# A change to a kernel

A Trainium2 kernel in raw Bass. Each change is traced through the code before it is run; then its result is given, and at the end why.

## The inputs

From the reference program:

~~~python
D_MODEL = 1024
BATCH = 1
SEQ = 2048
DEPTH = 1
DEC_BATCH = 8
DEC_SEQ = 4
PAST_LEN = 4096
PAGE_SIZE = 128
HEAD_DIM = 64
A_HEADS = 4
A_KV_HEADS = 2
A_WINDOW = 128
B_HEADS = 6
B_PATTERNS = ((128, 1), (512, 4), (2048, 16))
B_WINDOW_MAX = 2048
C_HEADS = 6
DECAY_LORA = 64
AAA_LORA = 64
GATE_LORA = 128
D_FF = 4 * D_MODEL
Q_BLOCK = 128
RMS_EPS = 1e-5
GN_EPS = 64e-5
A_Q = A_HEADS * HEAD_DIM
A_KV = A_KV_HEADS * HEAD_DIM
B_W = B_HEADS * HEAD_DIM
C_W = C_HEADS * HEAD_DIM
C_PROJ = 3 * C_W + DECAY_LORA + AAA_LORA + GATE_LORA
IN_COLS = A_Q + 2 * A_KV + 3 * B_W + C_PROJ
MIX_W = A_Q + B_W + C_W
IN_SPLITS = (A_Q, A_Q + A_KV, A_Q + 2 * A_KV, A_Q + 2 * A_KV + B_W,
             A_Q + 2 * A_KV + 2 * B_W, A_Q + 2 * A_KV + 3 * B_W)
C_SPLITS = (C_W, 2 * C_W, 3 * C_W, 3 * C_W + DECAY_LORA, 3 * C_W + DECAY_LORA + AAA_LORA)
kernel_name = 'hybrid_swa_sink_dilated_rwkv7_step'
~~~

The reference program's inputs, by name, type and shape:

~~~text
x_prompt: float32 [1, 2048, 1024]
x_sample: float32 [8, 4, 1024]
cache_a_k: float32 [1, 8, 128, 2, 64]
cache_a_v: float32 [1, 8, 128, 2, 64]
cache_b_k: float32 [1, 8, 2048, 6, 64]
cache_b_v: float32 [1, 8, 2048, 6, 64]
state_c_wkv: float32 [1, 8, 6, 64, 64]
state_c_shift: float32 [1, 8, 1408]
norm1_g: float32 [1, 1024]
norm2_g: float32 [1, 1024]
w_in: float32 [1, 1024, 3072]
w_out: float32 [1, 1024, 1024]
a_sink: float32 [1, 4]
c_mu: float32 [1, 1408]
c_w0: float32 [1, 384]
c_w2: float32 [1, 64, 384]
c_a0: float32 [1, 384]
c_a2: float32 [1, 64, 384]
c_g2: float32 [1, 128, 384]
c_k_k: float32 [1, 384]
c_k_a: float32 [1, 384]
c_r_k: float32 [1, 6, 64]
c_ln_w: float32 [1, 384]
c_ln_b: float32 [1, 384]
mlp_up: float32 [1, 1024, 4096]
mlp_down: float32 [1, 4096, 1024]
final_norm_g: float32 [1024]
~~~

## The kernel

This version passes the check below. Parts that the changes do not touch are left out, as marked.

~~~python
from collections import namedtuple
from contextlib import ExitStack
import numpy as np
import concourse.bass as bass
from concourse import mybir
F32 = mybir.dt.float32
F32R = mybir.dt.float32r
ACT = mybir.ActivationFunctionType
ALU = mybir.AluOpType
AX = mybir.AxisListType
P = 128
D = 1024
KC = D // P
SEQ, NB, NQ = 2048, 8, 4
# ... lines 15 to 47 left out
def keep_busy(pe, out, weights, moving, n):
    for _ in range(n):
        pe.matmul(out, weights, moving, start=True, stop=True)
# ... lines 51 to 54 left out
KH = KC // 2
# ... lines 56 to 67 left out
def project(nc, outer, xT, xtok, g1, ones, ident, w_fm, w_v, projT, vtok):
    with ExitStack() as ctx:
# ... lines 70 to 103 left out
        bank = [s.ps(n_(f"bank{i}"), [P, 512]) for i in range(8)]
# ... lines 105 to 147 left out
        both = lambda c: rows[:, 0:KC * 2 * CHUNKS[c][1]].rearrange("p (k t) -> p k t", k=KC)
        spare = lambda of, at, n, k: of[:, at:at + k * NC].rearrange("p (k t) -> p k t", k=k)[:, :, 0:n]
# ... lines 150 to 160 left out
        def split(ap, parts):
            at = [0]
            for part in parts:
                at.append(at[-1] + part.shape[1])
            return [ap[:, k0:k1, :] for k0, k1 in zip(at, at[1:])]
# ... lines 166 to 168 left out
        def _(sp):
# ... lines 170 to 185 left out
            def load_wa(q):
                if q == 2:
                    sp.wait_ge(v_done, NT)
                elif q >= 3:
# ... lines 190 to 243 left out
        def _(pe):
# ... lines 245 to 301 left out
            keep_busy(pe, bank[7][:, :], w_hi(NPQ - 1, 0)[:, 0, :], hh[:, 0:512], 15)
        @block.scalar
        def _(act):
# ... lines 305 to 334 left out
            def high_a(q):
# ... lines 336 to 338 left out
                elif q >= 2:
# ... lines 340 to 344 left out
            def high_h(c, i):
# ... lines 346 to 352 left out
                elif j >= T1:
# ... lines 354 to 371 left out
            for t in range(NT):
# ... lines 373 to 382 left out
                for i in {10: [0], 11: [1], 12: [2, 3], 13: [4], 14: [5], 15: [6]}.get(t, []):
# ... lines 384 to 403 left out
        def _(dve):
# ... lines 405 to 457 left out
            def sums(q, first=0, last=4):
                a21, a11, a12, a22 = (wslot(wa[q % 3][0], i) for i in range(4))
                s1, s2, s3, s4 = (wslot(ws[q % 2][0], i) for i in range(4))
                if first == 0:
# ... lines 462 to 464 left out
                    elif q >= 2:
# ... lines 466 to 515 left out
            for t in range(NT):
# ... lines 517 to 527 left out
                for k in {7: [0, 1, 2], 8: [3, 4, 5], 9: [6, 7]}.get(t, []):
                    norm(0, k)
                for i in {10: [0, 1], 11: [2, 3]}.get(t, []):
                    mix(0, i)
                for i in {11: [0], 12: [1], 13: [2, 3], 14: [4], 15: [5], 16: [6]}.get(t, []):
                    low_h(0, i)
            for q in range(NPQ):
# ... lines 535 to 542 left out
                elif q:
# ... lines 544 to 550 left out
                if c + 1 < len(CHUNKS):
                    for k in {2: [0, 1, 2], 3: [3, 4, 5], 4: [6, 7]}.get(i, []):
# ... lines 553 to 584 left out
def prompt_attention(nc, outer, projT, vtok, mask_w, mask_0, sinks, ident, mixT, shared):
# ... lines 586 to 603 left out
    with ExitStack() as ctx:
# ... lines 605 to 735 left out
        def _(pool):
# ... lines 737 to 749 left out
            def fill(n):
                pool.wait_ge(inverted, n + 1)
                if n >= DW:
                    pool.wait_ge(spread, (n - DW) // 2 + 1)
                pool.tensor_scalar(diag[:, n % DW, :], idt[:, :], rec[:, n % 8:n % 8 + 1], None,
                                   ALU.mult).then_inc(diagonal, 1)
# ... lines 756 to 758 left out
            for m in range(NM):
                u, t = tiles[m]
                for h in range(2):
                    fill(2 * m + h)
# ... lines 763 to 765 left out
        def _(pe):
            def score(m):
# ... lines 768 to 775 left out
                elif t == (NCL if u == 0 else 0):
# ... lines 777 to 799 left out
            def turn(m, i):
                u, t = tiles[m]
                at = turn_before[m] + i
# ... lines 803 to 805 left out
                if at >= 2:
                    if at % 2 == 0:
                        pe.wait_ge(v_copied, by_dve(at - 1))
                    else:
                        pe.wait_ge(s_copied, by_act(at - 1))
# ... lines 811 to 813 left out
                for h in heads:
                    for c in chunks:
                        n = 2 * m + h
                        tr = pe.transpose(tbank[at % 2][:, j, :], prob[n % PW][:, 1 + c * P:1 + (c + 1) * P], idt[:, :])
                        j += 1
                tr.then_inc(turned, 1)
            def copied(at):
                if at % 2 == 0:
                    pe.wait_ge(v_copied, by_dve(at + 1))
                else:
                    pe.wait_ge(s_copied, by_act(at + 1))
# ... lines 825 to 860 left out
            keep_busy(pe, tbank[0][:, 0, :], diag[:, 0, :], diag[:, 0, :], 12)
# ... lines 862 to 876 left out
            keep_busy(pe, tbank[0][:, 0, :], idt[:, :], idt[:, :], 12)
        def turn_copy(m, i, engine):
            u, t = tiles[m]
            at = turn_before[m] + i
# ... lines 881 to 883 left out
            engine.wait_ge(turned, at + 1)
            if kind == "near":
                if m >= NPN:
                    engine.wait_ge(near_used, m - NPN + 1)
                return (ptn[:, m % NPN, :, 0:nn, :],
                        tbank[at % 2][:, 0:2 * nn, :].rearrange("p (h j) q -> p h j q", h=2))
            if t % NCL == 0 and sup >= 2:
                wait_super(engine, sup - 2)
            if nh == 1:
                return (ptf[sup % 2][:, heads[0], 0:f, :, t % NCL, :],
                        tbank[at % 2][:, 0:f, :].rearrange("p j (g i) -> p j g i", g=NCL))
            if f == 1:
                return (ptf[sup % 2][:, :, 0, :, t % NCL, :],
                        tbank[at % 2][:, 0:2, :].rearrange("p h (g i) -> p h g i", g=NCL))
            return (ptf[sup % 2][:, :, 0:f, :, t % NCL, :],
                    tbank[at % 2][:, 0:2 * f, :].rearrange("p (h j) (g i) -> p h j g i", h=2, g=NCL))
        @block.scalar
        def _(act):
# ... lines 902 to 912 left out
            def copy_turn(m, i):
                at = turn_before[m] + i
                if at % 2 == 0:
# ... lines 916 to 935 left out
        def _(dve):
# ... lines 937 to 970 left out
            def copy_turn(m, i):
                at = turn_before[m] + i
                if at % 2:
# ... lines 974 to 1018 left out
    both = np.arange(2 * P)[None, :]
# ... lines 1020 to 1045 left out
class SampleAttention:
# ... lines 1047 to 1068 left out
        self.bank = s.ps("p3_bank", [P, 512])
# ... lines 1070 to 1131 left out
    def tensor(self, pe, slot):
        strip = lambda j: slice(STRIP * j, STRIP * (j + 1))
        def turn(chunks):
            for at, c0, w in chunks:
                tr = pe.transpose(self.bank[0:w, P * at:P * (at + 1)], self.row[:, c0:c0 + w], self.idt[:, :])
# ... lines 1137 to 1194 left out
    def scores_step(self, pe, n, job, i):
# ... lines 1196 to 1200 left out
        elif n:
# ... lines 1202 to 1338 left out
    mb = np.concatenate([offset_b(2048 + qn - sample_order()[None, :NKC])] + [own(g, offset_b(qn - qk)) for g in range(2)], 1)
    ma = np.concatenate([offset_a(A_WIN + qn - np.arange(A_WIN)[None, :])] + [own(g, offset_a(qn - qk)) for g in range(2)], 1)
    mb[head >= 6], ma[head >= 4] = 0.0, 0.0
    return mb.astype(np.float32), ma.astype(np.float32)
NP3 = 3
NZ = 11
GN_EPS = 64e-5
DECAY = float(np.exp(-0.5))
class Steps:
    def __init__(self, sem):
        self.sem, self.number, self.count, self.rehearse = sem, {}, 0, True
    def done(self, instruction, name, seg):
        self.count += 1
        if self.rehearse:
            self.number[name, seg] = self.count
        else:
            assert self.number[name, seg] == self.count, (name, seg)
            instruction.then_inc(self.sem, 1)
    def wait(self, eng, name, seg):
        if not isinstance(eng, Rehearsal) and (name, seg) in self.number:
            eng.wait_ge(self.sem, self.number[name, seg])
class Rehearsal:
    def __getattr__(self, name):
        return lambda *a, **k: self
def rwkv(nc, outer, tag, sample, src, shared, early, mixT, col0, state_out, side=None, ahead=None, stale=None):
    nb, nq = (NB, NQ) if sample else (1, 256)
    W = nb * nq
    C = NS if sample else 64
    nseg = 1 if sample else SEQ // W
    nch = W // C
    nc_ = 1 if sample else 2
    ngr = nch // nc_
    U = nc_ * NP3
    levels = [2] if sample else [2, 4, 8, 16, 32]
    parts = [slice(0, C), slice(HD, HD + C)] if sample else [slice(0, P)]
    half = lambda h: slice(HD * h, HD * h + HD)
    rows = lambda h: slice(HD * h, HD * h + C)
    with ExitStack() as ctx:
        s = Scope(nc, ctx, outer)
        n_ = lambda x: f"{tag}_{x}"
        z = s.sb(n_("z"), [P, NZ, nb, nq + 1]) if sample else shared.z
        th = s.sb(n_("th"), [P, W])
        sg = s.sb(n_("sg"), [P, W])
        big = lambda x: s.sb(n_(x), [P, NP3, W])
        several = lambda x, n: [big(f"{x}{i}") for i in range(n)]
        NPAR = 1 if sample else 2
        lw, av, kk, tA, tB, cs, Dp, Di, kp, yc = map(
            big, ("lw", "av", "kk", "tA", "tB", "cs", "Dp", "Di", "kp", "yc"))
        De_, be_, ka_, bv_, y_ = (several(x, NPAR) for x in ("De", "be", "ka", "bv", "y"))
        gg_ = several("gg", 1 if sample else 3)
        zs_ = [s.sb(n_(f"zs{i}"), [P, NZ, W]) for i in range(NPAR)]
        ar_ = [s.sb(n_(f"ar{i}"), [P, NP3, nch, 2, C]) for i in range(NPAR)]
        am = s.sb(n_("am"), [P, NP3, NB, C]) if sample else None
        vm = s.sb(n_("vm"), [P, NP3, NB, HD]) if sample else None
        um = s.sb(n_("um"), [P, NP3, NB, HD]) if sample else None
        par, omka, hka, hbias, w2, g2 = shared.par, shared.omka, shared.hka, shared.hbias, shared.w2, shared.g2
        hones, hmean, rko, id64, cc = shared.hones, shared.hmean, shared.rko, shared.id64, shared.cc
        hsum, hback = shared.hsum, shared.hback
        own_ = early if sample else shared
        mAB, mT1, mM1, idU, mL, scm = own_.mAB, own_.mT1, own_.mM1, own_.idU, own_.mL, own_.scm
        sh0, znew, rm = (early.sh0, early.znew, early.rm) if sample else (None, None, None)
        ksum = s.sb(n_("ksum"), [96, W])
        vsum = s.sb(n_("vsum"), [96, W])
        GA = s.sb(n_("GA"), [P, 2, nc_, NP3, 2, C])
        GB = s.sb(n_("GB"), [P, 2, nc_, NP3, 2, C])
        Tm = s.sb(n_("Tm"), [P, U, C])
        Tt = s.sb(n_("Tt"), [P, 2, U, C])
        Ys = s.sb(n_("Ys"), [P, U, C])
        ML = s.sb(n_("ML"), [P, len(levels), U, C])
        tok = s.sb(n_("tok"), [P, 2, 3, U, HD])
        rh = s.sb(n_("rh"), [P, NP3, HD])
        uu = s.sb(n_("uu"), [P, NP3, HD])
        NS0 = 1 if sample else 2
        S0 = early.S0 if sample else s.sb(n_("S0"), [P, NS0, NP3, nb, HD])
# ... lines 1413 to 1419 stand in the diff
        V = Steps(s.sem(n_("vector_step")))
        S = Steps(s.sem(n_("scalar_step")))
        E = Steps(s.sem(n_("tensor_step")))
        G = Steps(s.sem(n_("pool_step")))
        zeroed = s.sem(n_("zeroed"))
        MU, W0, A0, KK, KA, LNW, LNB, RK = 0, 11, 14, 17, 20, 23, 26, 29
        pv = lambda base, p, sl=slice(0, P): par[sl, base + p:base + p + 1]
        bank = lambda i, n, w: q[i][:, 0:n * w].rearrange("p (u w) -> p u w", u=n)
        packed = lambda i, sl: q[i][sl, 0:U * C].rearrange("p (u w) -> p u w", u=U)
        many = lambda ap, n: ap.unsqueeze(1).broadcast_to([ap.shape[0], n, *ap.shape[1:]])
        y_bank = lambda sl, p, c0, n: q[5][sl, p * C + c0:p * C + c0 + n]
        hops = [] if sample else [(c, k) for c in range(nc_) for k in ("rhs", "u", "y")]
        LL = len(levels)
        PIECES = 10
        last_c = nc_ - 1
        def walk(levels_of, hop, prepare, finish, special, extra):
            for i in range(PIECES + 1):
                prepare(0, i)
            for G_ in range(nseg * ngr + 1):
                seg, g = divmod(G_, ngr)
                before_ = divmod(G_ - 1, ngr)
                left = [(*before_, c, k) for c, k in hops] if G_ else []
                def between(left=left):
                    if left:
                        hop(*left.pop(0))
                def after(l, seg=seg, g=g):
                    i = g * LL + l
                    if i == PIECES - 1 and seg + 1 < nseg:
                        prepare(seg + 1, i)
                    if seg:
                        finish(seg - 1, i)
                    if seg + 1 < nseg:
                        prepare(seg + 1, i if i < PIECES - 1 else PIECES)
                    extra(seg * PIECES + i)
                if seg < nseg:
                    levels_of(seg, g, between, after)
                while left:
                    hop(*left.pop(0))
            special()
            for i in range(PIECES):
# ... lines 1460 to 1465 stand in the diff
                for p, h in some:
# ... lines 1467 to 1472 stand in the diff
                    p, h = queries.pop(0)
# ... lines 1474 to 1479 stand in the diff
                    name, t_, p, h = updates.pop(0)
                    if (p, h) == (0, 0):
                        W_(V, name, 0)
                    rows_by = (vm if name == "vm" else um)[rows(h), p].rearrange("p b v -> p (b v)")
                    mm = e.matmul(q[p][half(h), 0:NB * HD], tok[rows(h), 0, t_, p, :], rows_by,
# ... lines 1485 to 1493 stand in the diff
                    W_(S, "tanh", seg); W_(V, "bv", seg - 1); W_(V, "yn", seg - 3)
                    for p in range(NP3):
                        mm = e.matmul(pb[:, p, :], w2[0:64, p * P:(p + 1) * P], th[0:64, :], start=True, stop=True)
                    E.done(mm, "w_pre", seg)
                if i == 2:
                    W_(S, "lw", seg)
                    for p in range(NP3):
                        mm = e.matmul(pb[:, p, :], w2[64:128, p * P:(p + 1) * P], zs[64:128, 9, :], start=True, stop=True)
                    E.done(mm, "a_pre", seg)
                if i == 3:
                    W_(S, "av", seg); W_(G, "sgate", seg)
                    for p in range(NP3):
                        mm = e.matmul(pb[:, p, :], g2[:, p * P:(p + 1) * P], sg[:, :], start=True, stop=True)
                    E.done(mm, "g_pre", seg)
                if i == 4:
                    W_(S, "gg", seg); W_(V, "kk2", seg)
                    for p in range(NP3):
                        mm = e.matmul(pb[32 * p:32 * p + 32, 0, :], hsum[:, :], tB[:, p, :], start=True, stop=True)
                    E.done(mm, "kksum", seg)
                if i == 5 and sample:
                    W_(V, "rho", seg)
                    state_queries(2)
                if i == 7:
                    W_(V, "sinv", seg); W_(S, "sd", seg - 2); W_(V, "yc", seg - 2)
                    for p in range(NP3):
                        mm = e.matmul(pb[:, p, :], hback[:, p, :], ksum[:, :],
                                      start=True, stop=True)
                    E.done(mm, "kback", seg)
                if i == 9:
                    W_(V, "kkn", seg); W_(V, "rkp", seg); W_(V, "yn", seg - 2)
                    for p in range(NP3):
                        mm = e.matmul(pb[:, p, :], rko[:, p, :], tA[:, p, :], start=True, stop=True)
                    E.done(mm, "bonus", seg)
# ... lines 1527 to 1536 stand in the diff
                    for p in range(NP3):
                        mm = e.matmul(pb[:, p, :], hmean[:, :], y_[seg % NPAR][:, p, :], start=True, stop=True)
                    E.done(mm, "mean", seg)
                    update(1)
                if i == 7:
                    W_(S, "ysq", seg); W_(V, "yc", seg)
                    for p in range(NP3):
                        mm = e.matmul(pb[32 * p:32 * p + 32, 0, :], hsum[:, :], tB[:, p, :], start=True, stop=True)
                    E.done(mm, "var", seg)
                    update(1)
                if i == 8:
                    W_(V, "rsd", seg); W_(V, "kkn", seg + 2)
                    for p in range(NP3):
                        mm = e.matmul(pb[:, p, :], hback[:, p, :], vsum[:, :],
                                      start=True, stop=True)
# ... lines 1552 to 1558 stand in the diff
                gc = g * nc_ + c
                pc, ps = previous(gc, seg)
                pg = (seg * ngr + g) % 2
                ar = ar_[seg % NPAR]
                if k == "rhs":
                    W_(V, ("state", pc), ps); W_(S, ("y", pc), ps)
                    if seg == 0 and gc == 0:
                        e.wait_ge(zeroed, 2)
                    for p, h in heads(NP3):
                        o = q[3][rows(h), p * HD:(p + 1) * HD]
                        e.matmul(o, ar[half(h), p, gc, 0, :], S0[half(h), gc % 2, p, 0, :], start=True, stop=False)
# ... lines 1570 to 1581 stand in the diff
                        o = q[4][half(h), p * HD:(p + 1) * HD]
                        e.matmul(o, tok[rows(h), pg, 0, c * NP3 + p, :], uu[rows(h), p, :], start=True, stop=False)
                        mm = e.matmul(o, tok[rows(h), pg, 1, c * NP3 + p, :], tok[rows(h), pg, 2, c * NP3 + p, :],
                                      start=False, stop=True)
                    E.done(mm, ("s", gc), seg)
                    for p, h in heads(NP3):
                        o = q[3][half(h), p * C:(p + 1) * C]
                        e.matmul(o, S0[half(h), gc % 2, p, 0, :], ar[half(h), p, gc, 1, :], start=True, stop=False)
                        e.matmul(o, uu[rows(h), p, :], GA[rows(h), pg, c, p, 1, :], start=False, stop=False)
                        mm = e.matmul(o, tok[rows(h), pg, 2, c * NP3 + p, :], GB[rows(h), pg, c, p, 1, :],
                                      start=False, stop=True)
                    E.done(mm, ("y", gc), seg)
            def levels_of(seg, g, between, after):
                pg = (seg * ngr + g) % 2
                pgr, pse = (g - 1, seg) if g else (ngr - 1, seg - 1)
                ar, be, ka, zs = (x[seg % NPAR] for x in (ar_, be_, ka_, zs_))
                for name in ("rho", "alpha", "beta", "kappa"):
                    W_(V, name, seg)
                for c in range(nc_):
                    gc = g * nc_ + c
                    if c:
                        W_(V, ("gab", gc - 1), seg)
                    else:
                        W_(V, ("tt", pgr, LL - 1), pse); W_(V, ("t", pgr, LL - 2), pse)
                        W_(S, ("ys", pgr, LL - 1), pse)
                    for b, x in ((0, be), (1, ka)):
                        for p, h in heads(NP3):
# ... lines 1609 to 1614 stand in the diff
                                u, gc1 = c1 * NP3 + p, g * nc_ + c1
                                mm = e.matmul(q[2][rows(h), u * C:(u + 1) * C], ar[half(h), p, gc1, 0, :],
                                              be[half(h), p, gc1 * C:(gc1 + 1) * C], start=True, stop=True)
                        E.done(mm, ("m", g), seg)
                if sample:
                    state_queries(1)
                for i, x in enumerate((be, ka, zs)):
                    if i == 0:
                        W_(V, ("T1", g), seg)
                    else:
                        W_(V, ("gab", g * nc_ + last_c), seg)
                    b = (2, 0, 1)[i]
                    for c1 in range(nc_):
                        for p, h in heads(NP3):
                            u = c1 * NP3 + p
# ... lines 1630 to 1635 stand in the diff
                units = [(c * NP3 + p, h) for c in range(nc_) for p, h in heads(NP3)]
                col = lambda u: slice(u * C, (u + 1) * C)
                for l in range(LL):
                    if l:
                        W_(V, ("t", g, l - 1), seg)
                    else:
                        W_(S, ("tok", g, 1), seg); W_(G, ("tt2", g), seg); W_(V, ("T2", g), seg)
                    W_(G, ("ml", g, l), seg)
# ... lines 1644 to 1649 stand in the diff
                        W_(V, ("tt", g, l - 1), seg)
                    if l == 0:
                        W_(S, ("tok", g, 2), seg); W_(S, ("tok", g, 0), seg)
                    if l < LL - 1:
                        for u, h in units:
                            mm = e.matmul(q[1][rows(h), col(u)], Tt[rows(h), pg, u, :], Ys[rows(h), u, :],
                                          start=True, stop=True)
                        E.done(mm, ("dt", g, l), seg)
                    for u, h in units:
# ... lines 1659 to 1664 stand in the diff
                    return
                W_(S, ("tok", 0, 2), 0); W_(V, ("gab", 0), 0)
                state_queries(2)
                state_rows(heads(NP3)[1:])
                for p, h in heads(NP3):
# ... lines 1670 to 1686 stand in the diff
            walk(levels_of, hop, prepare, finish, special, extra)
        def scalar_walk(e):
            W_ = lambda st, name, seg: st.wait(e, name, seg)
            cols_ = lambda ap, c: ap[:, c * NP3:(c + 1) * NP3]
            def prepare(seg, i):
                zs, De, gg = zs_[seg % NPAR], De_[seg % NPAR], gg_[seg % len(gg_)]
                if i == 0:
                    W_(V, "mixed_w", seg); W_(E, "g_pre", seg - 1)
                    S.done(e.activation(th[0:64, :], zs[0:64, 9, :], ACT.Tanh), "tanh", seg)
                    S.done(e.activation(sg[:, :], zs[:, 10, :], ACT.Tanh, scale=0.5), "sgate", seg)
                if i in (2, 3):
                    name, src_, dst, base = ((), (), ("lw", "w_pre", lw, 0), ("av", "a_pre", av, 3))[i]
                    W_(E, src_, seg)
                    if i == 2:
                        W_(V, "cprev", seg - 1)
                    else:
                        W_(V, "beta0", seg - 1)
                    for p in range(NP3):
                        a = e.activation(dst[:, p, :], pb[:, p, :], ACT.Tanh, scale=0.5,
                                         bias=hbias[:, base + p:base + p + 1])
                    S.done(a, name, seg)
                if i == 4:
                    W_(E, "g_pre", seg); W_(V, "out", seg - 3)
                    S.done(e.activation(gg[:, :, :], pb[:, :, :], ACT.Copy), "gg", seg)
                    W_(V, "cprev", seg); W_(V, ("state", nch - 1), seg - 2); W_(V, "kappa", seg - 1)
                    S.done(e.activation(De[:, :, :], cs[:, :, :], ACT.Exp, scale=-DECAY), "De", seg)
                    S.done(e.activation(Dp[:, :, :], lw[:, :, :], ACT.Exp, scale=-DECAY), "Dp", seg)
                    S.done(e.activation(Di[:, :, :], cs[:, :, :], ACT.Exp, scale=DECAY), "Di", seg)
                if i == 5:
                    W_(V, "ssmax", seg)
                    S.done(e.activation(ksum[:, :], ksum[:, :], ACT.Sqrt), "sroot", seg)
                if i in (6, 7, 8, 9) and ahead and not isinstance(e, Rehearsal):
                    for k in (2 * i - 12, 2 * i - 11):
                        ahead.high(e, k)
            def finish(seg, i):
                if i == 6:
                    W_(V, "yc", seg); W_(E, "kksum", seg + 2)
                    S.done(e.activation(tB[:, :, :], yc[:, :, :], ACT.Square), "ysq", seg)
                if i == 7:
                    W_(E, "var", seg); W_(E, "vback", seg - 1)
                    S.done(e.activation(vsum[:, :], pb[0:96, 0, :], ACT.Sqrt, bias=cc[0:96, 0:1], scale=1.0 / HD), "sd", seg)
            def hop(seg, g, c, k):
                gc = g * nc_ + c
                pc, ps = (gc - 1, seg) if gc else (nch - 1, seg - 1)
                W_(E, (k, gc), seg)
                if k == "rhs":
                    W_(E, ("u", pc), ps)
                    S.done(e.activation(rh[:, :, :], bank(3, NP3, HD), ACT.Copy), ("rhs", gc), seg)
                elif k == "u":
                    W_(E, ("y", pc), ps)
                    S.done(e.activation(uu[:, :, :], bank(4, NP3, HD), ACT.Copy), ("u", gc), seg)
                else:
                    W_(V, "yc", seg - 2)
                    S.done(e.activation(y_[seg % NPAR][:, :, gc * C:(gc + 1) * C], bank(3, NP3, C), ACT.Copy), ("y", gc), seg)
            def levels_of(seg, g, between, after):
                pg = (seg * ngr + g) % 2
                pgr, pse = (g - 1, seg) if g else (ngr - 1, seg - 1)
                for i, b in enumerate((2, 0, 1)):
                    W_(E, ("tok", g, i), seg)
                    for sl in parts:
                        a = e.activation(tok[sl, pg, i], q[b][sl, 0:U * HD].rearrange("p (u w) -> p u w", u=U), ACT.Copy)
                    S.done(a, ("tok", g, i), seg)
                for l in range(LL):
                    W_(E, ("yl", g, l), seg); W_(E, ("dtt", *((g, l - 1) if l else (pgr, LL - 1))), seg if l else pse)
                    for sl in parts:
                        a = e.activation(Ys[sl], packed(0, sl), ACT.Copy)
                    S.done(a, ("ys", g, l), seg)
                    between()
                    after(l)
            def special():
                if not sample:
                    return
                W_(E, ("rhs", 0), 0)
# ... lines 1760 to 1768 left out
            def extra(slot):
                if side and not isinstance(e, Rehearsal):
                    side.scalar(e, slot)
            walk(levels_of, hop, prepare, finish, special, extra)
        def vector_walk(e):
# ... lines 1774 to 1776 left out
            def low(k0, k1):
                if ahead and not isinstance(e, Rehearsal):
# ... lines 1779 to 1785 left out
            def prepare(seg, i):
# ... lines 1787 to 1795 left out
                for name, blocks in {0: (("mixed_w", range(9, NZ)),), 1: (("mixed", range(9)),)}.get(i, ()):
# ... lines 1797 to 1824 left out
                if i == 5:
                    W_(E, "kksum", seg); W_(E, "kback", seg - 1)
                    V.done(e.tensor_scalar(ksum[:, :], pb[0:96, 0, :], 1e-24, None, ALU.max), "ssmax", seg)
# ... lines 1828 to 1835 left out
                if i == 7:
                    W_(E, "kback", seg)
                    V.done(e.tensor_tensor(kk[:, :, :], kk[:, :, :], pb[:, :, :], ALU.mult), "kkn", seg)
# ... lines 1839 to 1858 left out
                if i == PIECES:
                    W_(E, "bonus", seg)
                    V.done(e.tensor_tensor(bv[:, :, :], zs[:, 6:9, :], pb[:, :, :], ALU.mult), "bv", seg)
            def finish(seg, i):
                own = lambda name: W_(V, name, seg)
                if i == 6:
# ... lines 1865 to 1867 left out
                    V.done(e.tensor_tensor(yc[:, :, :], y_[seg % NPAR][:, :, :], pb[:, :, :], ALU.subtract), "yc", seg)
# ... lines 1869 to 1871 left out
                if i == 8:
                    W_(E, "vback", seg)
                    V.done(e.tensor_tensor(yc[:, :, :], yc[:, :, :], pb[:, :, :], ALU.mult), "yn", seg)
# ... lines 1875 to 1897 left out
            def levels_of(seg, g, between, after):
                G_ = seg * ngr + g
                pg = G_ % 2
                pgr, pse = (g - 1, seg) if g else (ngr - 1, seg - 1)
                old = divmod(G_ - 2, ngr)
# ... lines 1903 to 1963 left out
            def extra(slot):
                if side and not isinstance(e, Rehearsal):
                    side.vector(e, slot)
            walk(levels_of, hop, prepare, finish, special, extra)
        def pool_walk(e):
            W_ = lambda st, name, seg: st.wait(e, name, seg)
            nothing = lambda *a: None
            def shift(seg):
                if seg < nseg:
# ... lines 1973 to 1977 left out
                    W_(E, "a_pre", seg - 2); W_(S, "sgate", seg - 2); W_(E, ("tok", ngr - 1, 2), seg - 2)
# ... lines 1979 to 1989 left out
                    W_(S, "sgate", seg)
                    G.done(e.tensor_scalar(sg[:, :], sg[:, :], 0.5, 0.5, ALU.mult, ALU.add), "sgate", seg)
                if i == 2:
                    W_(S, "lw", seg)
                    G.done(e.tensor_scalar(lw[:, :, :], lw[:, :, :], 0.5, 0.5, ALU.mult, ALU.add), "lw", seg)
            def levels_of(seg, g, between, after):
                G_ = seg * ngr + g
                pg = G_ % 2
                pgr, pse = (g - 1, seg) if g else (ngr - 1, seg - 1)
                old = divmod(G_ - 2, ngr)
                mt = lambda sl, c: GA[sl, pg, c, :, 0, :]
                part = lambda c: slice(c * NP3, (c + 1) * NP3)
                for c in range(nc_):
                    W_(V, ("gab", g * nc_ + c), seg)
                    if c == 0:
                        W_(E, ("u", old[1] * nc_ + last_c), old[0]); W_(E, ("yl", pgr, 0), pse)
                    for sl in parts:
                        i = e.tensor_tensor(Tt[sl, pg, part(c)], mt(sl, c), many(mM1[sl], NP3), ALU.mult)
                    G.done(i, ("tt1", g, c), seg)
                    for sl in parts:
                        i = e.tensor_tensor(ML[sl, 0, part(c)], mt(sl, c), many(mL[sl, 0], NP3), ALU.mult)
                    if c == last_c:
                        G.done(i, ("ml", g, 0), seg)
                    W_(G, ("tt1", g, c), seg)
                    for sl in parts:
                        i = e.tensor_tensor(Tt[sl, pg, part(c)], Tt[sl, pg, part(c)], many(idU[sl], NP3), ALU.add)
                G.done(i, ("tt2", g), seg)
                for l in range(1, LL):
                    W_(E, ("yl", pgr, l), pse)
                    for sl in parts:
                        for c in range(nc_):
                            i = e.tensor_tensor(ML[sl, l, part(c)], mt(sl, c), many(mL[sl, l], NP3), ALU.mult)
                    G.done(i, ("ml", g, l), seg)
                for l in range(LL):
                    after(l)
            walk(levels_of, nothing, prepare, nothing, nothing, nothing)
        walks = ((tensor_walk, E), (scalar_walk, S), (vector_walk, V), (pool_walk, G))
        for program, steps in walks:
            program(Rehearsal())
        for _, steps in walks:
            steps.rehearse, steps.count = False, 0
        block = ctx.enter_context(nc.Block())
        @block.sync
        def _(sp):
            def store(seg):
                V.wait(sp, "out", seg)
                sp.dma_start(mixT[:, :, col0 + W * seg:col0 + W * (seg + 1)].rearrange("k p t -> p k t"), yc[:, :, :]).then_inc(stored, 16)
            if ahead:
                ahead.load(sp)
            if side:
                side.load_consts(sp)
                side.load_until(sp, 0)
            for seg in range(nseg):
                if seg:
                    V.wait(sp, "carry", seg - 1)
                    sp.dma_start(z[:, :, 0, 1:nq + 1], src[:, :, W * seg:W * (seg + 1)].rearrange("z p t -> p z t")).then_inc(z_in, 16)
                if side and seg:
                    side.load_until(sp, PIECES * (seg - 1) - 1)
                if seg > 2:
                    store(seg - 3)
                if side and seg:
                    side.load_until(sp, PIECES * (seg - 1) + 1)
                if side and seg == nseg - 1:
                    side.load_early(sp)
                    stale.clear(sp)
            for seg in range(max(nseg - 3, 0), nseg):
                if side:
                    side.load_until(sp, PIECES * (seg + 2) - 1)
                store(seg)
            if side:
                side.store(sp)
            V.wait(sp, ("state", nch - 1), nseg - 1)
            sp.dma_start(state_out, S1[:, :, :, :] if sample else S0[:, nch % 2]).then_inc(stored, 16)
            sp.wait_ge(stored, 16 * (nseg + 1))
# ... lines 2064 to 2070 stand in the diff
                pe.wait_ge(zeroed, 1)
            tensor_walk(pe)
        @block.scalar
        def _(act):
            act.wait_ge(c_in, 16 * n_consts)
            act.wait_ge(zeroed, 2 if sample else 1)
            scalar_walk(act)
        @block.vector
        def _(dve):
            dve.wait_ge(c_in, 16 * n_consts)
            if not sample:
                dve.memset(z[:, :, 0, 0:1], 0.0)
                dve.memset(cc[:, 0:1], GN_EPS)
                dve.tensor_scalar(hbias[:, :], par[:, W0:W0 + 6], 0.5, None, ALU.mult)
                dve.tensor_scalar(hka[:, :], par[:, KA:KA + 3], 0.5, None, ALU.mult)
                dve.tensor_scalar(omka[:, :], par[:, KA:KA + 3], -0.5, 1.0, ALU.mult, ALU.add)
                for p in range(NP3):
                    i = dve.tensor_scalar(rko[:, p, :], hones[:, :], pv(RK, p), None, ALU.mult)
                i.then_inc(zeroed, 1)
            if sample:
                dve.memset(tok[:, 0, 2].rearrange("p u w -> p (u w)"), 0.0)
                dve.memset(uu[:, :, :].rearrange("p u w -> p (u w)"), 0.0)
                dve.memset(am[:, :, :, :].rearrange("p a b c -> p (a b c)"), 0.0).then_inc(zeroed, 2)
            else:
                dve.memset(S0[:, 0].rearrange("p a b v -> p (a b v)"), 0.0).then_inc(zeroed, 1)
            vector_walk(dve)
        @block.gpsimd
        def _(pool):
            pool.wait_ge(c_in, 16 * n_consts)
            if not sample:
                pool.wait_ge(zeroed, 1)
            pool_walk(pool)
class RwkvShared:
    def __init__(self, nc, ctx, outer, cst, wts, zc):
        s = Scope(nc, ctx, outer)
        C, W, LL = 64, 256, 5
        self.zc = zc
        self.z = s.sb("cp_z", [P, NZ, 1, W + 1])
        self.par = s.sb("rw_par", [P, 32])
        self.omka = s.sb("rw_omka", [P, NP3])
        self.hka = s.sb("rw_hka", [P, NP3])
        self.hbias = s.sb("rw_hbias", [P, 6])
        self.w2 = s.sb("rw_w2", [P, 384])
        self.g2 = s.sb("rw_g2", [P, 384])
        self.hones = s.sb("rw_hones", [P, P])
        self.hmean = s.sb("rw_hmean", [P, P])
        self.rko = s.sb("rw_rko", [P, NP3, P])
        self.id64 = s.sb("rw_id64", [P, HD])
        self.cc = s.sb("rw_cc", [P, 1])
        self.hsum = s.sb("rw_hsum", [P, 32])
        self.hback = s.sb("rw_hback", [96, NP3, P])
        self.mAB = s.sb("cp_mAB", [P, 2, C])
        self.mT1 = s.sb("cp_mT1", [P, C])
        self.mM1 = s.sb("cp_mM1", [P, C])
        self.idU = s.sb("cp_idU", [P, C])
        self.mL = s.sb("cp_mL", [P, LL, C])
        self.scm = s.sb("cp_scm", [P, W])
        self.c_in = s.sem("rw_consts_in")
        self.z_in = s.sem("cp_z_in")
        self.consts = [(self.par[:, :], cst["par"]), (self.hones[:, :], cst["hones"]), (self.w2[:, :], wts["w2"]),
                       (self.g2[:, :], wts["g2"]), (self.hsum[:, :], cst["hsum"]), (self.hback[:, :, :], cst["hback"]),
                       (self.hmean[:, :], cst["hmean"]), (self.id64[:, :], cst["id64"]), (self.mAB[:, :, :], cst["cpAB"]),
                       (self.mT1[:, :], cst["cpT1"]), (self.mM1[:, :], cst["cpM1"]), (self.idU[:, :], cst["cpI"]),
                       (self.mL[:, :, :], cst["cpL"]), (self.scm[:, :], cst["cpscan"])]
        self.n_consts = len(self.consts)
    def load(self, sp):
        sp.dma_start(self.z[:, :, 0, 1:], self.zc[:, :, 0:256].rearrange("z p t -> p z t")).then_inc(self.z_in, 16)
        for dst, src in self.consts:
            sp.dma_start(dst, src).then_inc(self.c_in, 16)
class SampleEarly:
    def __init__(self, nc, ctx, outer, cst, zc, shift0, state0):
        s = Scope(nc, ctx, outer)
        self.ring = [s.sb(f"p3_ring{i}", [P, UNIT]) for i in range(3)]
        self.c_in = s.sem("cs_c_in")
        self.z_in = s.sem("cs_z_in")
        self.S0 = self.ring[0][:, :].rearrange("p (o a b v) -> p o a b v", o=1, a=NP3, b=NB)
        self.state0, self.zc, self.shift0, self.at = state0, zc, shift0, 0
        def take(*shape):
            n = int(np.prod(shape))
            names = " ".join("abcd"[:len(shape)])
            ap = self.ring[1][:, self.at:self.at + n]
            self.at += n
# ... lines 2153 to 2170 left out
def rwkv_constants():
    out = {}
    for tag, C, group, U, levels, W in (("cp", 64, 64, 6, [2, 4, 8, 16, 32], 256), ("cs", NS, NQ, 3, [2], NS)):
# ... lines 2174 to 2183 left out
        out[tag + "scan"] = f32(np.arange(W)[None] % group != 0 + 0 * np.arange(P)[:, None])
    same = (np.arange(P)[:, None] // HD == np.arange(P)[None, :] // HD).astype(np.float32)
    out["hones"], out["hmean"] = same, same / HD
# ... lines 2187 to 2254 left out
        self.bank = [s.ps(f"m_bank{i}", [P, 512]) for i in range(8)]
# ... lines 2256 to 2458 left out
def mlp(nc, outer, hand, x2, w_up, w_dn, fg, sel, uT, y_out):
# ... lines 2460 to 2462 left out
    with ExitStack() as ctx:
# ... lines 2464 to 2472 left out
        pair = lambda of, at=0: of[:, at:at + UN].rearrange("p (f t) -> p f t", f=2)
# ... lines 2474 to 2539 left out
        spare = lambda of, at, n, k: of[:, at:at + k * NC].rearrange("p (k t) -> p k t", k=k)[:, :, 0:n]
        def split(ap, parts):
            at = [0]
            for part in parts:
                at.append(at[-1] + part.shape[1])
            return [ap[:, k0:k1, :] for k0, k1 in zip(at, at[1:])]
# ... lines 2546 to 2723 left out
        def _(act):
# ... lines 2725 to 2753 left out
            def high_wd(j):
# ... lines 2755 to 2757 left out
                elif j == 1:
                    act.wait_ge(p_done, NPR * NUP)
                act.activation(wdh[j % 2], wdr[j % 2], ACT.Copy).then_inc(wd_high, 1)
            def high_ut(e):
# ... lines 2762 to 2764 left out
                elif e:
# ... lines 2766 to 2812 left out
        def _(dve):
# ... lines 2814 to 2834 left out
            def mix(c, i):
                f = fresh(c)
                at = 4 * (KH + c - 1)
                if i == 0:
                    dve.wait_ge(h_in, 32 * c)
                else:
                    dve.wait_ge(hand.mixed, at + i)
# ... lines 2842 to 2934 left out
            for q in range(NUP):
# ... lines 2936 to 2942 left out
                elif q:
# ... lines 2944 to 3037 left out
    I = {k: np.asarray(v) for k, v in inputs.items()}
# ... lines 3039 to 3108 left out
~~~

## The check

Each version is built for the chip and then run in the instruction-level simulator with its race detector on. The run must end, and the outputs must be finite and agree with the reference within bounds. A version can fail by a data race, a semaphore race, a deadlock, NaN or inf, wrong values, a read of memory that it has not written, or a refusal by the build. The simulator fills memory that was never written with NaN and refuses most reads of bytes that still belong to an earlier tile. The race detector takes semaphore waits and drains, with what follows from them, as order. Queue order serves between TensorE's matmuls and transposes, except in the row-tile case below; on another engine it does not order a compute instruction's write after an earlier compute instruction's read, whatever the distance. It also counts as data races, when nothing orders them, two engines on one PSUM bank and 32-partition quadrant, reads included; two matmuls from different row tiles of one tiling mode into one bank and quadrant; and two Pool instructions in which different Q7 cores both read or both write the same 16 partitions, the cores being counted from each operand's start partition. A wait on an engine's compute instruction covers its earlier compute instructions. Most reads of SBUF or PSUM bytes last written under another tensor's name are refused, padding included.

## Change 1, to the kernel above

~~~diff
--- before.py
+++ after.py
@@ -1413,7 +1413,8 @@
         S1 = s.sb(n_("S1"), [P, NP3, nb, HD])
         q = [s.ps(n_(f"q{i}"), [P, 512]) for i in range(6 if sample else 5)]
         pbanks = s.ps(n_("pb"), [P, 4, 256])
-        pb = pbanks[:, 0:NP3, 0:W]
+        pb = pbanks[:, 0, 0:NP3 * W].rearrange("p (a w) -> p a w", a=NP3) if sample else pbanks[:, 0:NP3, 0:W]
+        idle_bank = pbanks[:, 2, 0:P]
         c_in, z_in = own_.c_in, own_.z_in
         n_consts = own_.n_consts
         stored = s.sem(n_("stored"))
@@ -1460,6 +1461,9 @@
                 finish(nseg - 1, i)
         def tensor_walk(e):
             W_ = lambda st, name, seg: st.wait(e, name, seg)
+            def fill(n, at=4):
+                if not isinstance(e, Rehearsal):
+                    keep_busy(e, idle_bank if sample else q[at][:, 0:P], hones[:, :], hones[:, :], n)
             def heads(n):
                 return [(p, h) for p in range(n) for h in range(2)]
             def state_rows(some):
@@ -1467,6 +1471,7 @@
                     for b in range(NB):
                         e.matmul(q[3][rows(h), p * HD:(p + 1) * HD], am[half(h), p, b, :], S0[half(h), 0, p, b, :],
                                  start=(p == 0 and b == 0), stop=False)
+                    fill(1)
             queries = heads(NP3)
             def state_queries(n):
                 for _ in range(n):
@@ -1474,6 +1479,7 @@
                     for b in range(NB):
                         e.matmul(y_bank(half(h), p, NQ * b, NQ), S0[half(h), 0, p, b, :],
                                  ar_[0][half(h), p, 0, 1, NQ * b:NQ * (b + 1)], start=(p == 0 and b == 0), stop=False)
+                    fill(1)
             updates = [(name, t_, p, h) for t_, name in ((1, "vm"), (0, "um")) for p, h in heads(NP3)] if sample else []
             def update(n):
                 for _ in range(min(n, len(updates))):
@@ -1485,9 +1491,8 @@
                                   start=(name == "vm"), stop=(name == "um"))
                     if not updates:
                         E.done(mm, ("s", 0), 0)
-            def fill(n):
-                if not isinstance(e, Rehearsal):
-                    keep_busy(e, q[4][:, 0:P], hones[:, :], hones[:, :], n)
+                    elif len(updates) % 2 == 0:
+                        fill(1)
             def prepare(seg, i):
                 zs = zs_[seg % NPAR]
                 if i == 1:
@@ -1527,10 +1532,7 @@
                     if sample:
                         state_queries(1)
                 if seg == 0:
-                    fill(({1: 3, 2: 3, 3: 2} if sample else {1: 6, 2: 6, 3: 5, 4: 16, 7: 3, 9: 7}).get(i, 0))
-            def last_fill(n):
-                if not isinstance(e, Rehearsal):
-                    keep_busy(e, q[4 if sample else 3][:, 0:P], hones[:, :], hones[:, :], n)
+                    fill(({1: 3, 2: 3, 3: 2, 4: 2, 7: 1} if sample else {1: 6, 2: 6, 3: 5, 4: 16, 7: 3, 9: 7}).get(i, 0))
             def finish(seg, i):
                 if i == 5:
                     W_(S, ("y", nch - 1), seg); W_(V, "bv", seg); W_(V, "yn", seg - 1); W_(V, "ssmax", seg + 2)
@@ -1552,7 +1554,7 @@
                     E.done(mm, "vback", seg)
                     update(len(updates))
                 if seg == nseg - 1:
-                    last_fill(({8: 24} if sample else {5: 6, 7: 8, 8: 34}).get(i, 0))
+                    fill(({8: 24} if sample else {5: 6, 7: 8, 8: 34}).get(i, 0), 3)
             def previous(gc, seg):
                 return (gc - 1, seg) if gc else (nch - 1, seg - 1)
             def hop(seg, g, c, k):
@@ -1570,12 +1572,16 @@
                         mm = e.matmul(o, GB[rows(h), pg, c, p, 0, :], tok[rows(h), pg, 2, c * NP3 + p, :],
                                       start=False, stop=True)
                     E.done(mm, ("rhs", gc), seg)
+                    if seg == nseg - 1 and g == ngr - 1 and c:
+                        fill(2, 2)
                 elif k == "u":
                     W_(S, ("rhs", gc), seg); W_(V, ("tt", g, LL - 1), seg); W_(V, ("state", pc), ps)
                     for p, h in heads(NP3):
                         mm = e.matmul(q[4][rows(h), p * HD:(p + 1) * HD], Tt[rows(h), pg, c * NP3 + p, :],
                                       rh[rows(h), p, :], start=True, stop=True)
                     E.done(mm, ("u", gc), seg)
+                    if seg == nseg - 1 and g == ngr - 1:
+                        fill(2, 2)
                 else:
                     W_(S, ("u", gc), seg)
                     for p, h in heads(NP3):
@@ -1609,6 +1615,8 @@
                             mm = e.matmul(q[b][rows(h), p * 2 * C:(p + 1) * 2 * C], x[half(h), p, gc * C:(gc + 1) * C],
                                           ar[half(h), p, gc].rearrange("p a c -> p (a c)"), start=True, stop=True)
                     E.done(mm, ("gab", gc), seg)
+                    if sample:
+                        fill(2)
                     if c == 0:
                         for c1 in range(nc_):
                             for p, h in heads(NP3):
@@ -1630,6 +1638,8 @@
                             f = x[half(h), p + (6 if i == 2 else 0), (g * nc_ + c1) * C:(g * nc_ + c1 + 1) * C]
                             mm = e.matmul(q[b][rows(h), u * HD:(u + 1) * HD], f, id64[half(h), :], start=True, stop=True)
                     E.done(mm, ("tok", g, i), seg)
+                    if sample:
+                        fill(1)
                 if sample:
                     W_(V, "am", 0)
                     state_rows(heads(NP3)[0:1])
@@ -1644,6 +1654,8 @@
                     for u, h in units:
                         mm = e.matmul(q[0][rows(h), col(u)], ML[rows(h), l, u, :], Tm[rows(h), u, :], start=True, stop=True)
                     E.done(mm, ("yl", g, l), seg)
+                    if sample:
+                        fill(3)
                     between()
                     W_(S, ("ys", g, l), seg)
                     if l:
@@ -1659,6 +1671,8 @@
                         mm = e.matmul(q[2][rows(h), col(u)], Ys[rows(h), u, :], Tt[rows(h), pg, u, :],
                                       start=True, stop=True)
                     E.done(mm, ("dtt", g, l), seg)
+                    if sample:
+                        fill(1)
                     after(l)
             def special():
                 if not sample:
@@ -1670,17 +1684,20 @@
                     mm = e.matmul(q[3][rows(h), p * HD:(p + 1) * HD], GB[rows(h), 0, 0, p, 0, :], tok[rows(h), 0, 2, p, :],
                                   start=False, stop=(p == NP3 - 1))
                 E.done(mm, ("rhs", 0), 0)
+                fill(3)
                 W_(S, ("rhs", 0), 0); W_(V, ("tt", 0, LL - 1), 0)
                 for p, h in heads(NP3):
                     mm = e.matmul(q[4][rows(h), p * HD:(p + 1) * HD], Tt[rows(h), 0, p, :], rh[rows(h), p, :],
                                   start=True, stop=True)
                 E.done(mm, ("u", 0), 0)
+                fill(3)
                 W_(S, ("u", 0), 0)
                 for p, h in heads(NP3):
                     o = y_bank(half(h), p, 0, C)
                     e.matmul(o, uu[rows(h), p, :], GA[rows(h), 0, 0, p, 1, :], start=False, stop=False)
                     mm = e.matmul(o, tok[rows(h), 0, 2, p, :], GB[rows(h), 0, 0, p, 1, :], start=False, stop=(p == NP3 - 1))
                 E.done(mm, ("y", 0), 0)
+                fill(2)
             def extra(slot):
                 if side and not isinstance(e, Rehearsal):
                     side.tensor(e, slot)
@@ -2064,7 +2081,7 @@
         @block.tensor
         def _(pe):
             if sample:
-                keep_busy(pe, q[4][:, 0:P], hones[:, :], hones[:, :], 16)
+                keep_busy(pe, idle_bank, hones[:, :], hones[:, :], 16)
             pe.wait_ge(c_in, 16 * n_consts)
             if not sample:
                 keep_busy(pe, q[4][:, 0:P], hones[:, :], hones[:, :], 22)
~~~

### Trace

1. Hunks in order.
- `pb` for the sample moves to `pbanks[:, 0, 0:NP3 * W]`, and `idle_bank = pbanks[:, 2, 0:P]` is new.
- `fill` moves to the top of `tensor_walk`, takes `at`, and writes `idle_bank` (sample) or `q[at]` (prompt).
- `state_rows`, `state_queries` and `update` gain `fill(1)`.
- `prepare` gains sample fills at i=4 and i=7.
- `last_fill` goes; `finish` calls `fill(.., 3)`.
- `hop` gains `fill(2, 2)` in "rhs" (c nonzero) and in "u", last group only.
- `levels_of` gains sample fills after gab, tok, yl and dtt.
- `special` gains fills after rhs, u and y.
- The opening sample `keep_busy` moves from `q[4]` to `idle_bank`.

2. Geometry. `pbanks` is [P, 4, 256] fp32: 1024 values, 4096 bytes, two banks. Indices 0 and 1 lie in the first bank, 2 and 3 in the second. The `q` tensors are 512 fp32 each, exactly one bank, so six of them plus two is eight banks and nothing shifts by a fraction of a bank. For the sample W = 8*4 = 32, so `pb` takes 96 columns of the first bank. `idle_bank` is columns 0 to 127 of the second bank. No allocation changes size.

3. Does the new `pb` view keep its shape? `rearrange("p (a w) -> p a w", a=3)` gives [P, 3, 32], the shape of the old slice. `pb[:, p, :]` is 32 columns at 32p, and `pb[0:96, 0, :]` is columns 0 to 31. The printed consumers (`lw`, `av`, `gg`, `ssmax`, `sd`, `kkn`, `bv`, `yc`, `yn`) index it that way or take it whole. For the prompt the conditional picks the old expression, so 3*256 columns are never sliced from a 256-wide index.

4. All three `pb` parts now share a bank; formerly part 2 sat in the second. Can a start flag destroy another part? The Trainium skill's PSUM page says that `first_mm` clears bits, not data, over the bank and written quadrants. Every printed `pb` matmul has `start=True, stop=True`, so no part relies on a kept bit; the data of parts 0 and 1 survives the write of part 2.

5. Can PE write one part while ScalarE or VectorE reads another? Trips in order for seg 0:
- `w_pre` waits "tanh"; `lw` waits `w_pre`, issued after all three matmuls.
- `a_pre` waits `W_(S, "lw", seg)`, attached to the third activation.
- `g_pre` waits "av"; `kksum` waits "gg".
- `kback` waits "sinv", which comes after "ssmax" read `pb`.
- `bonus` waits "kkn".
- The `mean` group in `finish` waits "bv"; `var` waits "yc"; `vback` waits "rsd".

Each wait covers the whole three-part read. `w_pre` contracts over partitions 0:64 and `a_pre` over 64:128, two row tiles, but the "lw" round trip separates them. Nothing depended on part 2 having its own bank.

6. Who else touches the second bank in the sample? Only `fill` and the opening `keep_busy` name it: no reader, no other engine, no other matmul. All of those use `hones[:, :]` as both operands, K = 128, M = 128, one row tile, so queue order suffices between them. The accumulating groups live in `q[3]` (state_rows), `q[5]` (y_bank), and `q[p]` (update). A fill between two of their matmuls has `start=True`, but its zero region is the second `pb` bank, so their bits stay.

7. Are the fill's operands written? `hones` is `shared.hones`, the tensor the old sample `keep_busy` read at the same place, before `c_in`. `rw_hones` belongs to `RwkvShared`, loaded by its own `load`; the sample reads it under that name. The destination is PSUM, written by TensorE and never read.

8. Do the fills disturb step numbers? `fill` does nothing when `e` is a `Rehearsal` and never calls `E.done`. In `update`, the `elif len(updates) % 2 == 0` belongs to `if not updates`, so the last update still does `E.done(mm, ("s", 0), 0)`; 12 updates give fills when 10, 8, 6, 4, 2 remain. In `special` each fill follows an `E.done`, so `mm` is not replaced. `fill` is defined before the closures that call it.

9. The prompt's `fill(2, 2)` writes `q[2][:, 0:128]`. Who may still be reading that bank? `hop` for the last group (seg 7, g 1, with nseg 8, ngr 2) runs at `G_` = 16, where `levels_of` is skipped. The hop list is rhs0, u0, y0, rhs1, u1, y1. At rhs0, c = 0, so no fill. At u0 the code first does `W_(V, ("tt", g, LL - 1), seg)`; the last `dtt` into `q[2]` is at l = 4, and this is VectorE's step after it. Only then does `fill(2, 2)` come. At rhs1 and u1 that wait is already past.

10. Other readers of `q[2]`: ScalarE's tok 0 copy (`b` = 2 for i = 0) precedes the dtt writes and was waited for through `W_(S, ("tok", g, 0), seg)` at l = 0. VectorE's T1 read is waited for by `W_(V, ("T1", g), seg)`. The VectorE lines that read dtt are left out; from the names, "tt" is that read, as the next group's gab wait on `("tt", pgr, LL - 1)` also shows, guarding the reuse of `q[2]` by "m".

11. Is anything in `q[2]` needed after the fills? Group 1 of segment 7 is the last; later hops use `q[3]` and `q[4]`, `finish` uses `pb`. The fill is full-array, the dtt matmuls are 64-row tiles; the "tt" wait orders the two anyway.

12. `finish` fills at `q[3]` for the prompt: same counts and same bank as `last_fill` had. At i = 5 the wait `W_(S, ("y", nch - 1), seg)` precedes it, ending ScalarE's read of `q[3]`. For the sample they move off `q[4]` to the idle bank, removing a contact.

13. The opening `keep_busy` runs before the `c_in` wait, as it did on `q[4]`; it now hits another bank of the same fresh block. No engine of this block reads that bank, and the preceding phase ended its own block.

14. Weighing. Bits, collisions, step counts and shapes close on printed lines. The riskiest new access is `fill(2, 2)` into `q[2]`, closed by `W_(V, ("tt", g, LL - 1), seg)` in the c = 0 "u" hop. The remaining doubt is in left-out VectorE lines. The forecast is that the version passes.

Verdict before the run: it passes the check (chance of passing: 92 in 100).

### Result

The version passed the check. It also gave the right result on a Trainium2 chip.

## Why change 1 passed

A near version failed with a data race:

~~~text
PsumBankConflict: PSUM bank conflict (core 0): Activation READ(cp_pb) and the earlier PE WRITE(cp_pb) both use PSUM bank 7, partitions 0-31, and nothing orders them: the earlier instruction is PE instruction #5299 and engine Activation is only synchronized with PE instructions through #5293.
Prior Instruction I-11839 :  PE Matmult out=[dt.float32@cp_pb_set+768:[[1024, 128], [1, 128]]] in=[dt.float32@rw_hones_set:[[128, 128], [1, 128]], dt.float32@rw_hones_set:[[128, 128], [1, 128]]] start_tensor_calc=True stop_tensor_calc=True tile_size=(128, 128) tile_position=(0, 0) 
[cut]
~~~

From that version to this one (the hunks that bear on the fault; 4 others are left out):

~~~diff
--- before.py
+++ after.py
@@ -1414,5 +1414,6 @@
         q = [s.ps(n_(f"q{i}"), [P, 512]) for i in range(6 if sample else 5)]
         pbanks = s.ps(n_("pb"), [P, 4, 256])
-        pb = pbanks[:, 0:NP3, 0:W]
+        pb = pbanks[:, 0, 0:NP3 * W].rearrange("p (a w) -> p a w", a=NP3) if sample else pbanks[:, 0:NP3, 0:W]
+        idle_bank = pbanks[:, 2, 0:P]
         c_in, z_in = own_.c_in, own_.z_in
         n_consts = own_.n_consts
@@ -1461,7 +1462,7 @@
         def tensor_walk(e):
             W_ = lambda st, name, seg: st.wait(e, name, seg)
-            def fill(n):
+            def fill(n, at=4):
                 if not isinstance(e, Rehearsal):
-                    keep_busy(e, pbanks[:, 3, 0:P], hones[:, :], hones[:, :], n)
+                    keep_busy(e, idle_bank if sample else q[at][:, 0:P], hones[:, :], hones[:, :], n)
             def heads(n):
                 return [(p, h) for p in range(n) for h in range(2)]
~~~

The place that could most easily have broken is the bank that takes the idle matmuls. `pbanks` is [P, 4, 256] fp32, so indices 2 and 3 share its second bank.

The near version sent every fill to `pbanks[:, 3, 0:P]`, in the prompt too. There `pb = pbanks[:, 0:NP3, 0:W]` has W = 256, so part 2 lies in that same bank. The message gives exactly this write: a PE matmul of `rw_hones` by itself to `cp_pb_set+768`, with Activation reading `cp_pb` in bank 7, unordered. Disjoint columns do not help.

A fill follows `E.done`, so ScalarE's wait on a step such as `w_pre` does not cover it. PE #5299 is six past #5293, which likely points to a six-matmul `prepare` fill beside the read for `lw` or `av`; the message does not name the pair.

Two lines keep this version right. `idle_bank if sample else q[at][:, 0:P]` keeps the prompt's fills out of `pbanks`. For the sample, W = 32, and the new `pb` packs 96 columns into the first bank, leaving the second to TensorE alone.

The rule, two engines on one bank and quadrant, comes from the message, and the Trainium skill's PSUM page states it too.

The trace in hindsight. Step 6 decided it for the sample: only `fill` and the opening `keep_busy` name the second bank, and nothing reads it. Steps 2 and 3 supply the geometry, and step 1 the prompt's `q[at]` target. Steps 9 and 10 take the VectorE read behind "tt" from left-out lines and names; the clean run settles that doubt for the simulator, and the chip run gave the right result. Step 13's remark that "the preceding phase ended its own block" was a guess from lines not printed. The final step named `fill(2, 2)` as the riskiest access; the near run shows the sharper risk was a fill in the prompt's `pb` bank.

To carry over. When dummy matmuls are added after a signalled matmul, work out the physical bank of their output in every mode of the shared code, and check that no other engine reads any column of that bank unordered. A wait on the earlier signalled matmul does not cover the later dummies.
